# A change to a kernel

A Trainium2 kernel in raw Bass. Each change is traced through the code before it is run; then its result is given, and at the end why.

## The inputs

From the reference program:

~~~python
D_MODEL = 1024
BATCH = 1
SEQ = 256
DEPTH = 2
EPS = 1e-6
SSD_HEAD_DIM = 64
SSD_INNER = D_MODEL
SSD_HEADS = SSD_INNER // SSD_HEAD_DIM
SSD_GROUPS = 2
SSD_STATE = 128
SSD_CONV = 4
SSD_CHUNK = 128
SSD_XBC = SSD_INNER + 2 * SSD_GROUPS * SSD_STATE
MLA_HEADS = D_MODEL // 128
MLA_NOPE = 128
MLA_ROPE = 64
MLA_V = 128
MLA_Q_LORA = D_MODEL // 2
MLA_KV_LORA = D_MODEL // 4
MLA_QBLOCK = 128
ROPE_THETA = 10000.0
GDN_HEAD_K = 128
GDN_HEAD_V = 128
GDN_V_HEADS = D_MODEL // GDN_HEAD_V
GDN_QK_HEADS = GDN_V_HEADS // 2
GDN_CONV = 4
GDN_CHUNK = 64
GDN_QK = GDN_QK_HEADS * GDN_HEAD_K
GDN_VW = GDN_V_HEADS * GDN_HEAD_V
GDN_QKV = 2 * GDN_QK + GDN_VW
N_BRANCH = 3
D_FF = 4 * D_MODEL
IN_SIZES = (SSD_INNER, SSD_XBC, SSD_HEADS, MLA_Q_LORA, MLA_KV_LORA, MLA_ROPE,
            GDN_QKV, GDN_VW, GDN_V_HEADS, GDN_V_HEADS, N_BRANCH * D_MODEL)
GRID_W = 64
CTX_LEN = 256
N_MIXERS = 2
NA_HEADS = 16
NA_HEAD_DIM = D_MODEL // NA_HEADS
WIN_H = 8
WIN_W = 16
HG_HEADS = 8
def setup_inputs(seed=0):
    out = dict(first_inputs(seed))
    for name, value in second_inputs(seed + 1).items():
        if name != "x":
            out[name + "_2"] = value
    return out
def setup_inputs(seed=0):
    import zlib
    import numpy as np
    out = dict(_drawn_inputs(seed))
    spreads = {}
    factors = {'ssd_conv_b': 5.538,
     'ssd_d': 5.605,
     'ssd_norm_g': 3.997,
     'mla_q_norm_g': 8.0,
     'mla_kv_norm_g': 8.0,
     'gdn_norm_g': 7.365,
     'norm1_g_2': 6.145,
     'norm2_g_2': 3.082,
     'na_q_gain_2': 8.0,
     'na_k_gain_2': 8.0,
     'na_rpb_2': 7.372,
     'hg_lower_2': 6.313,
     'hg_norm_g_2': 8.0}
    for name, (base, spread) in spreads.items():
        noise = np.random.default_rng([zlib.crc32(name.encode()), seed]).standard_normal(out[name].shape)
        drawn = base * np.exp(spread * noise) if base else spread * noise
        out[name] = jnp.asarray(drawn.astype(out[name].dtype))
    for name, factor in factors.items():
        out[name] = (out[name] * factor).astype(out[name].dtype)
    return out
~~~

## The kernel

This version passes the check below. Parts that the changes do not touch are left out, as marked.

~~~python
import numpy as np
import concourse.bass as bass
from concourse import mybir
from contextlib import ExitStack
F32 = mybir.dt.float32
F32R = mybir.dt.float32r
AHEAD = 2
POOL_EVERY = 3
I32 = mybir.dt.int32
ALU = mybir.AluOpType
ACT = mybir.ActivationFunctionType
AX = mybir.AxisListType
EPS = 1e-6
T = 256
# ... lines 15 to 35 left out
CONSTS = ["ident", "ones", "tri", "bd64", "btri", "bstrict", "cone0", "cone1", "m0", "causal",
# ... lines 37 to 41 left out
    out, at = {}, 0
# ... lines 43 to 46 left out
class Queue:
    def __init__(self, sem):
        self.sem, self.items, self.n, self.held = sem, [], 0, []
    def __call__(self, fn, waits, signal=True):
        waits = [*self.held, *waits]
        self.held = []
        self.items.append((fn, waits, signal))
# ... lines 54 to 58 left out
    def play(self, eng):
        seen = {}
        for fn, waits, signal in self.items:
            for sem, value in waits:
                if value > seen.get(sem.num, 0):
                    eng.wait_ge(sem, value)
# ... lines 65 to 69 left out
    def tt(self, out, a, b, op, *w):
        return self(lambda e: e.tensor_tensor(out, a, b, op), w)
# ... lines 72 to 75 left out
    def stt(self, out, a, s, b, op0, op1, *w):
        return self(lambda e: e.scalar_tensor_tensor(out=out, in0=a, scalar=s, in1=b, op0=op0, op1=op1), w)
    def cp(self, out, a, *w):
        return self(lambda e: e.tensor_copy(out, a), w)
# ... lines 80 to 83 left out
    def fill(self, out, v, *w):
        return self(lambda e: e.memset(out, v), w)
# ... lines 86 to 90 left out
    def act(self, out, a, func, *w, bias=None, scale=1.0, acc=None):
        def fn(e):
            kw = {}
            if bias is not None:
                kw["bias"] = bias
            if acc is not None:
                kw["accum_out"] = acc
            return e.activation(out, a, func, scale=scale, **kw)
        return self(fn, w)
    def cp(self, out, a, *w):
        return self(lambda e: e.activation(out, a, ACT.Copy), w)
class Tensor(Queue):
    holds = 0
    def mm(self, parts, *w):
        self.holds = self.holds + sum(1 if p[1].dtype == F32R else 2 for p in parts)
        for i, (out, l, r, start, stop) in enumerate(parts):
            t = self(lambda e, o=out, l=l, r=r, s=start, p=stop: e.matmul(o, l, r, start=s, stop=p),
                     w if i == 0 else (), signal=i == len(parts) - 1)
        return t
    def tr(self, parts, ident, *w):
# ... lines 111 to 115 left out
class Machine:
    def __init__(self, nc, ctx, d, plan):
        self.nc, self.ctx, self.d = nc, ctx, d
        self.plan_known = plan is not None
        self.pe, self.dv, self.ac, self.po = (
            c(self.sem(n)) for c, n in ((Tensor, "pe"), (Elementwise, "dv"), (Scalar, "ac"), (Elementwise, "po")))
        self.sp = Queue(self.sem("sp"))
        self.spseen = []
        self.ps = self.pb("ps", [128, 8, 512])
        self.bfree = [[] for _ in range(8)]
        self.bheld = [False] * 8
        self.bi = 0
        base = (nc.sbuf_base + 31) // 32 * 32
        self.slab = self.sb("slab", [128, ARENA])
        self.ring = self.sb("ring", [128, (2 * RAW + HI) * SLOT])
        self.home = base
        self.names = 0
        self.raw = [self.ring[:, i * SLOT:(i + 1) * SLOT] for i in range(2 * RAW)]
        self.raw2 = [self.ring[:, 2 * i * SLOT:2 * (i + 1) * SLOT].rearrange("p (c k n) -> p k c n", c=2, k=8) for i in range(RAW)]
        at = ARENA
        at += 2 * RAW * SLOT
        self.lows2 = [self.rounded(ARENA + 2 * i * SLOT, 2 * SLOT) for i in range(RAW)]
        self.highs2 = [self.rounded(at + 2 * i * SLOT, 2 * SLOT) for i in range(HI // 2)]
        half = lambda v: [a[:, i * SLOT:(i + 1) * SLOT] for a in v for i in range(2)]
        self.low, self.high = half(self.lows2), half(self.highs2)
        self.rsem = [self.sem(f"raw{i}") for i in range(RAW)]
        self.rfree = [[] for _ in range(RAW)]
        self.hfree = [[] for _ in range(HI)]
        self.units = 0
        self.highs = 0
        self.plan, self.starts, self.unit_of = [], [], []
        for chunk in plan or []:
            self.planned(chunk)
        self.asked = []
        self.ready = []
        self.flip = 0
        self.extra = []
    def sem(self, n):
        return self.ctx.enter_context(self.nc.semaphore("s_" + n))
    def sb(self, n, shape, dt=F32):
        return self.ctx.enter_context(self.nc.sbuf_tensor(n, shape, dt))
    def pb(self, n, shape):
        return self.ctx.enter_context(self.nc.psum_tensor(n, shape, F32))
    def rounded(self, at, n):
        self.names += 1
        t = self.nc.alloc_sbuf_tensor_at(f"r{self.names}", [128, n], F32R, offset=self.home + 4 * at)
        return t[:, 0:n]
    def mark(self, n):
        if self.plan_known:
# ... lines 165 to 170 stand in the diff
        return b, self.bfree[b]
    def give(self, b, *tokens):
        self.bfree[b] = list(tokens)
        self.bheld[b] = False
    def barrier(self):
        now = [q.here() for q in (self.pe, self.dv, self.ac, self.po)]
        for q in (self.pe, self.dv, self.ac, self.po):
            q.held = list(now)
        self.extra = list(now)
    def dma(self, out, src, sem, waits=(), count=[0]):
        self.sp.items.append((lambda e: e.dma_start(out, src).then_inc(sem, 16), list(waits), False))
    def planned(self, chunk):
        if chunk[2] % 2 == 0:
            self.starts.append(len(self.plan))
# ... lines 185 to 188 left out
    def fetch(self):
        name, layer, c = self.plan[self.starts[self.units]]
        s = self.units % RAW
        src = self.d[name][layer, c // 2]
        at = 2 * s * SLOT
        self.dma(self.ring[:, at:at + src.shape[1]], src, self.rsem[s], self.rfree[s])
        self.units += 1
    def prepare(self):
        p = len(self.ready)
        name, layer, c = self.plan[p]
# ... lines 199 to 208 left out
        kn = lambda v: v.rearrange("p (k n) -> p k n", n=cols)
# ... lines 210 to 214 left out
        hi, lo = self.high[h][:, 0:n], self.low[i][:, 0:n]
# ... lines 216 to 219 left out
    def weight(self, name, layer, c):
        i = len(self.asked)
        self.asked.append((name, layer, c))
        if not self.plan_known:
            self.planned((name, layer, c))
        while c % 2 == 0 and self.units < min(self.unit_of[i] + RAW, len(self.starts)):
            self.fetch()
        while len(self.ready) < min(i + 1 + AHEAD, len(self.plan)):
            self.prepare()
        return self.ready[i]
    def done(self, w, token):
        self.rfree[w[2]] = [token]
        if w[3] is not None:
            self.hfree[w[3]] = [token]
    def splits(self, dst, src, ws):
        out = []
        for i in range(0, src.shape[1], 2):
# ... lines 237 to 265 stand in the diff
        hi, lo = dst
        t = self.ac.cp(hi, src, *w)
        return self.dv.tt(lo, src, hi.bitcast(F32), ALU.subtract, t, *w)
    def lin(self, *args):
        for _ in self.lins(*args):
            pass
    def lins(self, name, layer, chunks, x, n, evac, w):
        cols = MATS[name][2]
        rows = spans(name)
        per = 512 // n
        tiles = [(c, j) for c in chunks for j in range(cols // 128)]
        wt = None
        for g in range(0, len(tiles), per):
            group = tiles[g:g + per]
            b, fr = self.bank()
            for jj, (c, j) in enumerate(group):
                o = self.ps[:, b, jj * n:(jj + 1) * n]
                cs = slice(j * 128, (j + 1) * 128)
                for r, (k0, k1) in enumerate(rows):
                    if j == 0:
                        wt = self.weight(name, layer, c * len(rows) + r)
                    (wh, wl), tok, _, _ = wt
                    parts = [(o, a[:, k - k0, cs], v[:, k, 0:n], k == 0 and i == 0,
                              k == rows[-1][1] - 1 and i == 2) for k in range(k0, k1)
                             for i, (a, v) in enumerate(((wh, x[0]), (wh, x[1]), (wl, x[0])))]
                    if g + jj == 0:
                        for k in range(k0, k1):
                            t = self.pe.mm(parts[3 * (k - k0):3 * (k - k0) + 3], tok, *fr, w[k])
                    else:
                        t = self.pe.mm(parts, tok, *fr)
                    if j == cols // 128 - 1:
                        self.done(wt, t)
            out = self.ps[:, b, 0:len(group) * n].rearrange("p (a n) -> p a n", n=n)
            self.give(b, *evac(g, len(group), out, t))
            if (tiles[g][0] * len(rows) // 2) != (((tiles[g + per][0]) * len(rows)) // 2 if g + per < len(tiles) else -1):
                yield
    def fill(self, *jobs):
        for job in jobs:
            next(job, None)
# ... lines 305 to 307 left out
    def lint(self, name, layer, chunks, x, blocks, evac, *w):
        k_, _, cols, _ = MATS[name]
        kt = k_ // 128
        at = 0
        both = 2 if cols == 128 else 1
        for c in range(chunks[0], chunks[-1] + 1, both):
            ws = [self.weight(name, layer, c + i) for i in range(both)]
# ... lines 315 to 334 left out
    def copy(self, out, src, *w):
        self.flip ^= 1
        return self.ac.cp(out, src, *w) if self.flip else self.dv.cp(out, src, *w)
    def stats(self, src, nt, per, n, inv, lhs, rs, sq, eps, *w):
        t = self.ac.act(sq[:, 0:nt, 0:n], src, ACT.Square, *w)
        groups = nt // per
        pb = 512 // n
        for g in range(0, groups, pb):
            m = min(pb, groups - g)
            b, fr = self.bank()
            tm = self.pe.mm([(self.ps[:, b, j * n:(j + 1) * n], lhs, sq[:, (g + j) * per + k, 0:n], k == 0,
                              k == per - 1) for j in range(m) for k in range(per)], t, *fr)
            o = rs[:, g:g + m, 0:n]
            t1 = self.ac.act(o, self.ps[:, b, 0:m * n].rearrange("p (a n) -> p a n", a=m), ACT.Ln, tm,
                             bias=eps, scale=inv)
# ... lines 350 to 355 stand in the diff
    def __init__(self, m):
        self.m, self.t, self.at, self.top = m, m.slab, 0, 0
    def pair(self, kt, n):
        out = []
        for _ in range(2):
            ap = self(kt * n)
            out.append(self.m.rounded(self.at - kt * n, kt * n).rearrange("p (k n) -> p k n", k=kt))
        return out
    def __call__(self, *dims):
# ... lines 365 to 368 left out
        self.top = max(self.top, self.at)
# ... lines 370 to 373 left out
def modulation(M, S):
    t0 = M.ac.act(S["silc"], S["cvec"], ACT.Silu, *S["tx"])
    turned = [[], []]
    def turn(layer, g, t):
        b, fr = M.bank()
# ... lines 379 to 384 left out
    def pieces(layer):
        before = None
        for g in range(24):
            ws = [M.weight("ada", layer, 2 * g + j) for j in range(2)]
# ... lines 389 to 403 left out
def first_block(M, A, S):
    pe, dv, ac, po, ps = M.pe, M.dv, M.ac, M.po, M.ps
    C, x = S["c"], S["x"]
    ident = C["ident"]
    ones = C["ones"]
    one = ones[:, 0:1]
    eps = S["eps"]
    tx = S["tx"]
    base = A.at
    ang, kk, r, pos = A(T), A(T), A(T), A(T)
    v0, _ = S["vec1"]
    t = dv.cp(pos, S["pos"], *tx)
    t = dv.ts(ang, pos, v0["inv"], None, ALU.mult, None, t)
    tabs = []
    for tab, shift in ((S["cos"], 0.25), (S["sin"], 0.0)):
        t = dv.ts(kk, ang, 0.15915494309189535, shift, ALU.mult, ALU.add, t)
        t = dv.ts(kk, kk, MAGIC, None, ALU.add, None, t)
        t = dv.ts(kk, kk, MAGIC, None, ALU.subtract, None, t)
        t = dv.stt(r, kk, -TWO_PI_1, ang, ALU.mult, ALU.add, t)
        t = dv.stt(r, kk, -TWO_PI_2, r, ALU.mult, ALU.add, t)
        t = dv.stt(r, kk, -TWO_PI_3, r, ALU.mult, ALU.add, t)
        if shift:
            t = dv.ts(r, r, 1.5707963267948966, None, ALU.add, None, t)
        t = dv.ts(r, r, 3.1415925, -3.1415925, ALU.min, ALU.max, t)
        t = ac.act(tab, r, ACT.Sin, t)
# ... lines 429 to 434 stand in the diff
        xn = A.pair(8, T)
        mixed, gate, y, sq = (A(8, T) for _ in range(4))
# ... lines 437 to 445 stand in the diff
                return tokens
            return M.lins("win", layer, range(4 * chunk, 4 * chunk + 8), xn, T, eg, txn)
        def silus(chunk, dst, tokens):
            def ez(i, m, p, t):
                tokens[:] = [ac.act(dst[:, i:i + m, :], p, ACT.Silu, t)]
                return tokens
            return M.lins("win", layer, range(chunk, chunk + 8), xn, T, ez, txn)
        def branch_out(yop, ty, wname, gate, tg, first, ms=None):
            M.mark("  out " + wname)
            ts = []
            def eo(i, m, p, t):
# ... lines 457 to 459 left out
                t2 = dv.tt(mixed[:, i:i + m, :], mixed[:, i:i + m, :], gate[:, i:i + m, :], ALU.add, t1)
                if ms is not None:
                    t2 = M.split([v[:, i:i + m, :] for v in ms], mixed[:, i:i + m, :], t2)
# ... lines 463 to 467 left out
        def conv(pad, dst, wname, tz, after):
            wv = V[wname]
            def ev(i0, m, p, t):
                tc = ac.cp(pad[:, i0:i0 + m, 3:3 + T], p, t)
                ts = [dv.ts(dst[:, i, :], pad[:, i, 0:T], wv[:, 4 * i:4 * i + 1], None, ALU.mult, None, tc, tz)
                      for i in range(i0, i0 + m)]
                for j in range(1, 4):
                    ts = [dv.stt(dst[:, i, :], pad[:, i, j:j + T], wv[:, 4 * i + j:4 * i + j + 1], dst[:, i, :],
                                 ALU.mult, ALU.add, ts[i - i0]) for i in range(i0, i0 + m)]
                after(i0, m, ts[-1])
                return [tc]
            return ev
        M.mark("small")
        sm, sp, sa, sb_, sc = A(2, 32), A(2, 24), A(2, 24), A(2, 24), A(2, 24)
        smask = A(48)
# ... lines 483 to 493 stand in the diff
        tk = dv.ts(smask.rearrange("p (a b) -> p a b", a=2), sa, 0.01, None, ALU.is_lt, None, te)
        t = dv.pick(sb_.rearrange("p a b -> p (a b)"), smask.bitcast(I32), sc.rearrange("p a b -> p (a b)"), t, tk, tl)
# ... lines 496 to 501 stand in the diff
        Q = ps[:, b, 64:144].rearrange("p (a b) -> p a b", a=5)
        parts = []
        for c in range(2):
            parts += [(P[:, c, 0:16], C["tri"], dA[:, c, 0:16], True, True),
                      (P[:, c, 16:24], C["btri"], dA[:, c, 16:24], True, True),
                      (Q[:, 2 * c, 0:8], C["cone0"], dA[:, c, 16:24], True, True),
                      (Q[:, 2 * c + 1, 0:8], C["cone1"], dA[:, c, 16:24], True, True)]
        parts += [(Q[:, 4, 0:16], ones, dA[:, 0, 0:16], True, True)]
        tm = pe.mm(parts, t, *fr)
        t1 = ac.cp(cum, P, tm)
        t2 = ac.cp(tot[:, 0:4, 0:8], Q[:, 0:4, 0:8], tm)
        t3 = ac.cp(tot[:, 4, :], Q[:, 4, :], tm)
        t4 = ac.act(etot[:, 0:4, 0:8], Q[:, 0:4, 0:8], ACT.Exp, tm)
# ... lines 515 to 530 stand in the diff
        tq = dv.stt(acc[:, 0:4, :], acc[:, 0:4, :], 128 ** -0.5, rs[:, 0:4, :], ALU.mult, ALU.mult, t)
        tk = dv.tt(acc[:, 4:8, :], acc[:, 4:8, :], rs[:, 4:8, :], ALU.mult, t)
        M.finish(job)
        A.at = top
        tsl, tzz = tsl[0], []
        zjob = silus(44, z, tzz)
        qT, kT, vT = acc[:, 0:4, :], acc[:, 4:8, :], acc[:, 8:16, :]
        M.barrier()
# ... lines 539 to 541 left out
        AT, X, XT = (A(16, 128) for _ in range(3))
        Y = mixed.rearrange("p a (b c) -> p (a b) c", c=128)
        BT = gate.rearrange("p a (b c) -> p (a b) c", c=128)
        u, wT = X, BT
        for c in range(2):
            cs = slice(c * 128, c * 128 + 128)
# ... lines 548 to 556 left out
        for c in range(2):
            cs = slice(c * 128, c * 128 + 128)
            for g in range(2):
                p0 = c * 8 + 4 * g
# ... lines 561 to 563 left out
                P = ps[:, b, :].rearrange("p (a b) -> p a b", a=4)
# ... lines 565 to 576 left out
                for j in range(2):
                    h = 2 * g + j
                    parts += [(ps[:, b, j * 256:j * 256 + 128], kT[:, h, cs], kT[:, h, cs], True, True),
                              (ps[:, b, j * 256 + 128:j * 256 + 256], kT[:, h, cs], qT[:, h, cs], True, True)]
                t = pe.mm(parts, tq, tk, *fr)
                P = ps[:, b, :].rearrange("p (j w t) -> p j w t", j=2, w=2)
                D4 = D.rearrange("p (a r) t -> p a r t", r=2)
                t1 = dv.tt(AT[:, p0:p0 + 4, :].rearrange("p (a r) t -> p a r t", r=2), D4,
                           bc(P[:, :, 0:1, :], [128, 2, 2, 128]), ALU.mult, td, t)
                t2 = dv.tt(qkT[:, p0:p0 + 4, :].rearrange("p (a r) t -> p a r t", r=2), D4,
                           bc(P[:, :, 1:2, :], [128, 2, 2, 128]), ALU.mult, td, t)
                M.give(b, t1, t2)
# ... lines 589 to 595 stand in the diff
            if True:
                p0 = c * 8 + 4 * g
                t1 = tat[c, g]
                b, fr = M.bank()
                t = pe.tr([(ps[:, b, j * 128:j * 128 + 128], AT[:, p0 + j, :]) for j in range(4)], ident, t1, *fr)
                A4 = BT[:, p0:p0 + 4, :]
                t = dv.tt(A4, ps[:, b, :].rearrange("p (a b) -> p a b", a=4),
                          bc(beta[:, c, 4 * g:4 * g + 4].unsqueeze(2), [128, 4, 128]), ALU.mult, t, tb)
                M.give(b, t)
                tab[c, g] = t
        for c, g in order:
            if True:
                p0 = c * 8 + 4 * g
                t = tab[c, g]
                A4 = BT[:, p0:p0 + 4, :]
                b, fr = M.bank()
                t1 = pe.tr([(ps[:, b, j * 128:j * 128 + 128], A4[:, j, :]) for j in range(4)], ident, t, *fr)
                t1 = ac.cp(AT[:, p0:p0 + 4, :], ps[:, b, :].rearrange("p (a b) -> p a b", a=4), t1)
                M.give(b, t1)
# ... lines 615 to 652 stand in the diff
        eg = sc[:, :, 0:8]
        eb = sc[:, :, 8:16]
        ed = sc[:, :, 16:24]
        t = ac.act(eg, cum[:, :, 16:24], ACT.Exp)
        teb = dv.tt(eb, eg, beta, ALU.mult, t)
        for c in range(2):
            for half in range(2):
                hp = slice(64 * half, 64 * half + 64)
                t = dv.tt(ed[hp, c, :], tot[hp, 2 * c + half, 0:8], cum[hp, c, 16:24], ALU.subtract)
        ted = ac.act(ed, ed, ACT.Exp, t)
        for c in range(2):
            kv = bc(ktok[:, c, :, :].unsqueeze(2), [128, 4, 2, 128])
            for dst, s, tw, q in ((kbg, eb, teb, dv), (kd, ed, ted, dv)):
                sv = s[:, c, :].rearrange("p (a r) -> p a r", r=2).unsqueeze(3)
                tlast = q.tt(dst[:, 8 * c:8 * c + 8, :].rearrange("p (a r) t -> p a r t", r=2), kv,
# ... lines 668 to 687 left out
        for n in range(4):
# ... lines 689 to 694 left out
            for g in range(2):
                p0 = 8 * c + 4 * g
# ... lines 697 to 706 left out
            if n < 3:
                for g in range(2):
                    p0 = 8 * c + 4 * g
                    b, fr = M.bank()
                    t2 = pe.mm([(ps[:, b, j * 128:j * 128 + 128], kd[hp, p0 + j, :], u[hp, p0 + j, :], True, True)
                                for j in range(4)], tvn[g], tlast, *fr)
                    P = ps[:, b, :].rearrange("p (a b) -> p a b", a=4)
# ... lines 714 to 741 left out
        ty = dv.stt(o, o, V["gn"], z, ALU.mult, ALU.mult, t, *tzz)
        M.barrier()
        A.at = top
        branch_out(o, ty, "wgo", gate1, tg1, True)
        M.barrier()
        A.at = keep
        M.mark("ssd proj")
        z = A(8, T)
        acc = A(12, T)
        top = A.at
        pad = A(12, T + 3)
        tz = po.fill(pad[:, :, 0:3], 0.0)
# ... lines 754 to 758 left out
        ta = tcv[0]
        M.barrier()
        A.at = top
        lat = M.slab[:, ARENA - 8 * T:ARENA].rearrange("p (a b) -> p a b", a=8)
# ... lines 763 to 771 left out
        tl = ac.act(sc[:, 0, 0:16], cum[:, 0, 0:16], ACT.Identity, scale=-1.0)
# ... lines 773 to 795 left out
        for c in range(2):
# ... lines 797 to 811 left out
            if c == 0:
# ... lines 813 to 819 left out
                for g in range(2):
                    b, fr = M.bank()
                    t = pe.mm([(ps[:, b, :], Bt[:, g, :], Xs[:, 512 * g:512 * g + 512], True, True)], tx_, tbt, *fr)
                    th = ac.cp(Hs[:, g, :], ps[:, b, :], t)
                    M.give(b, th)
        for c in range(2):
            cs = slice(c * 128, c * 128 + 128)
            L, te, txd = L2[:, c, :, :], tes[c], txs[c]
            tyt = []
            for g in range(2):
# ... lines 830 to 836 left out
                else:
                    b2, fr2 = M.bank()
                    t2 = pe.mm([(ps[:, b2, :], acc[:, 10 + g, cs], Hs[:, g, :], True, True)], th, *fr2)
# ... lines 840 to 859 left out
        t = M.stats(y, 8, 4, T, 1 / 512, ones, rs, sq, eps, t)
        for g in range(2):
            t = dv.tt(y[:, 4 * g:4 * g + 4, :], y[:, 4 * g:4 * g + 4, :], bc(rs[:, g:g + 1, :], [128, 4, T]), ALU.mult, t)
        ty = dv.tt(y, y, bc(V["sn"].unsqueeze(2), [128, 8, T]), ALU.mult, t)
        M.barrier()
        A.at = keep
        M.finish(latjob)
        M.finish(gjob)
        branch_out(y, ty, "wso", gate, tg2, False)
        M.barrier()
        A.at = keep
        M.mark("mla proj")
        tl = tlat
        qn, kn = A.pair(4, T), A.pair(2, T)
# ... lines 874 to 882 stand in the diff
        M.lint("wuv", layer, range(2), kn, 2, lambda m, c0, p, t: [M.copy(vt[:, m, c0:c0 + 512], p, t)], tk[-1])
        tkk = [ac.here(), dv.here()]
        def rope(a, bb, n, w):
            cs_, sn_ = (bc(S[k].unsqueeze(1), [128, n, T]) for k in ("cos", "sin"))
            m1, m2 = sq[:, 0:n, :], sq[:, 4:4 + n, :]
            t1 = dv.tt(m1, bb, sn_, ALU.mult, *w)
            t2 = dv.tt(m2, a, sn_, ALU.mult, *w)
            t3 = dv.tt(a, a, cs_, ALU.mult, t2)
            t4 = dv.tt(bb, bb, cs_, ALU.mult, t1)
            t3 = dv.tt(a, a, m1, ALU.subtract, t3)
            return dv.tt(bb, bb, m2, ALU.add, t4)
        trk = rope(lat[:, 6:7, :], lat[:, 7:8, :], 1, [*tl, pe.here(), dv.here(), *tabs])
        trq = rope(q12[:, 8:10, :], q12[:, 10:12, :], 2, [*tqq, dv.here()])
        M.barrier()
        M.mark("mla attn")
        scale = 192 ** -0.5
# ... lines 899 to 901 left out
        def scores(i, hp):
# ... lines 903 to 916 left out
            P = ps[:, b, :].rearrange("p (a b) -> p a b", a=2)
# ... lines 918 to 925 left out
            for j in range(2):
                te = ac.act(Pv[:, j, 0:nk], Pv[:, j, 0:nk], ACT.Exp, t1, bias=mx[:, k0 + j:k0 + j + 1],
                            scale=scale, acc=den[:, k0 + j:k0 + j + 1])
# ... lines 929 to 963 left out
        for n in range(len(steps) + 2):
# ... lines 965 to 970 left out
            M.fill(ada if n % 2 else gjob)
        M.finish(gjob)
        ty = ac.here()
        M.barrier()
        A.at = keep
        ms = A.pair(8, T)
        tm = branch_out(y, ty, "wmo", gate, tg3, False, ms)
# ... lines 978 to 988 stand in the diff
        tmp = [A(2, T) for _ in range(3)]
        free = [[] for _ in range(3)]
        def up(i, m, p, t):
            s = (i // 2) % 3
            f = tmp[s]
            t1 = ac.act(f, p, ACT.Relu, t, *free[s])
            t2 = dv.tt(f, f, f, ALU.mult, t1, txn[-1])
            free[s] = [M.split([v[:, i:i + 2, :] for v in hid], f, t2)]
# ... lines 997 to 1011 stand in the diff
def second_block(M, A, S, tx0):
    pe, dv, ac, po, ps = M.pe, M.dv, M.ac, M.po, M.ps
    C, x = S["c"], S["x2"]
    ident, ones, eps = C["ident"], C["ones"], S["eps"]
    LAT, CTX = slice(0, 256), slice(256, 512)
    cases = (LAT, CTX)
    tx = [tx0, *S["tx"]]
    for layer in range(2):
        V, tv = S["vec2"][layer]
        last = layer == 1
        base = A.at
        M.mark("ada")
        mod, A1, A2 = S["mods"][layer], A(8, 2), A(8, 2)
        h = A.pair(8, 512)
        early = A.at
        tmp = A(6144)
        sq = tmp[:, 0:4096].rearrange("p (a b) -> p a b", a=8)
        rs = tmp[:, 4096:6144].rearrange("p (a b) -> p a b", a=4)
        keep = A.at
        M.finish(S["ada"][layer])
# ... lines 1032 to 1053 stand in the diff
            den, mx = A(8, 16), A(8, 16)
            M.lin("nqkv", 0, range(8), h, 512, lambda i, m, p, t: [M.copy(q[:, i:i + m, :], p, t)], th)
            M.lin("nqkv", 0, range(8, 16), h, 512, lambda i, m, p, t: [M.copy(k[:, i:i + m, :], p, t)], th)
            tqk = [ac.here(), dv.here()]
            M.lint("nqkv", 0, range(16, 24), h, 4, lambda m, c0, p, t: [M.copy(vt[:, m, c0:c0 + 256], p, t)], th[-1])
            tvv = [ac.here(), dv.here()]
            M.mark("na norm")
            w = tqk
            for src, gain, f in ((q, "qg", 0.125), (k, "kg", 1.0)):
                for g in range(2):
                    s4 = slice(4 * g, 4 * g + 4)
                    t = M.stats(src[:, s4, :], 4, 1, 512, 1 / 64, C["bd64"], rs, sq, eps, *w)
                    t = dv.tt(src[:, s4, :], src[:, s4, :], rs, ALU.mult, t)
# ... lines 1067 to 1070 left out
            M.barrier()
            M.mark("na attn")
            bias = sq
            oF = h
# ... lines 1075 to 1078 left out
            def scores(i, hp):
                qs = slice(128 * i, 128 * i + 128)
                lat = i < 2
# ... lines 1082 to 1085 left out
                if lat and hp % 4 == 0:
                    M.dma(bv, M.d["rpb"][i, bs], S["bsem"][bs], [*tbw[bs], first])
                    bt[bs] = (S["bsem"][bs], 16 * (i + 1))
# ... lines 1089 to 1093 left out
                for j in range(2):
# ... lines 1095 to 1098 left out
                    if lat:
                        t1 = dv.tt(Pv[:, LAT], ps[:, b, LAT], bv[:, hd % 8, :], ALU.add, t, bt[bs], *tpf[s])
                        t2 = ac.cp(Pv[:, CTX], ps[:, b, CTX], t1, *tpf[s])
# ... lines 1102 to 1125 left out
            def mixed_values(i, hp):
# ... lines 1127 to 1143 left out
                if hp == 7:
                    for g in range(2):
# ... lines 1146 to 1148 left out
                        tof.append(t1)
                        M.give(b, M.split([v[:, 4 * g:4 * g + 4, 128 * i:128 * i + 128] for v in oF],
# ... lines 1151 to 1153 left out
            for n in range(len(steps) + 2):
                if n < len(steps):
                    scores(*steps[n])
                if 1 <= n <= len(steps):
                    turned(*steps[n - 1])
                if n >= 2:
                    mixed_values(*steps[n - 2])
                if n % 2:
                    M.fill(S["ada"][1])
# ... lines 1163 to 1169 stand in the diff
            B, K = A(8, 512), A(8, 512)
            St, AA = A(8, 128), A(8, 2, 256)
            masks = S["trig"][:, 0:480]
            lb, p0_, mm_ = A(32), A(16), A(16)
            g_ = M.slab[:, early - 8192:early - 4096].rearrange("p (a b) -> p a b", a=8)[:, :, CTX]
            tgg = []
            def eg(i, m, p, t):
                tgg[:] = [ac.act(g_[:, i:i + m, :], p, ACT.Silu, t)]
                return tgg
            gjob = M.lins("hin", 0, range(16, 24), h, 256, eg, th)
# ... lines 1180 to 1182 left out
            M.dma(tmp[:, 0:1920], M.d["imask"], S["isem"], [th[-1]])
            tmask = dv.cp(masks.bitcast(mybir.dt.uint8), tmp[:, 0:1920], (S["isem"], 16))
# ... lines 1185 to 1203 left out
            tz = po.fill(tmp[:, 1920:6144], 0.0, th[-1])
            o1 = ones[:, 0:1]
            for dr in range(2):
# ... lines 1207 to 1209 left out
                def ef(i, m, p, t, dr=dr):
                    t1 = ac.act(B[:, i:i + m, :], p, ACT.Sigmoid, t, tmask)
                    t2 = ac.act(K[:, i:i + m, :], p, ACT.Sigmoid, t, scale=-1.0)
# ... lines 1213 to 1218 left out
                job = M.lins("hin", 0, range(24 + 8 * dr, 32 + 8 * dr), h, 512, ef, th)
                rev = slice(None, None, -1)
                def sums(j0):
                    s4 = slice(j0, j0 + 4)
                    t = dv.ts(B[:, s4, :], B[:, s4, :], 1e-19, None, ALU.max, None, tef[-1])
                    t = ac.act(B[:, s4, :], B[:, s4, :], ACT.Ln, t)
                    for j in range(j0, j0 + 4):
                        lat, ctx = B[:, j, LAT], B[:, j, CTX]
# ... lines 1227 to 1289 left out
                def scaled(lv, i):
                    hf = 1 << lv
                    E3, Q3, K3 = sets[i]
                    (eq, ek), (qq, _), (_, kk) = sides(E3, hf), sides(Q3, hf), sides(K3, hf)
                    tq2[i] = po.tt(qq, sides(q[:, 4 * i:4 * i + 4, :], hf)[0], eq, ALU.mult, td[i], tqg, tz, *use[i])
                    tk2[i] = (po if lv % 2 else dv).tt(kk, sides(Kl[:, 4 * i:4 * i + 4, :], hf)[1], ek, ALU.mult, td[i], tk, tz, *use[i])
# ... lines 1296 to 1345 left out
                O = x[:, :, CTX]
                for j in range(0, 8, 2):
                    b, fr = M.bank()
                    parts = []
                    for a in range(2):
                        oo = ps[:, b, 256 * a:256 * a + 256]
                        parts.append((oo, St[:, j + a, :], sets[j // 4][1][:, (j + a) % 4, :], True, dr == 0))
# ... lines 1353 to 1355 left out
                    t = pe.mm(parts, *tq_, tst, *([t1] if dr else []), *fr)
                    P = ps[:, b, :].rearrange("p (a b) -> p a b", a=2)
                    if dr == 0:
                        to = dv.cp(O[:, j:j + 2, :], P, t)
                    else:
                        to = dv.tt(O[:, j:j + 2, :], O[:, j:j + 2, :], P, ALU.add, t)
                    M.give(b, to)
                M.barrier()
            t = M.stats(O, 8, 1, 256, 1 / 128, ones, S["rs8"](A, AA), sq, eps, to)
# ... lines 1365 to 1375 stand in the diff
        tmp2 = [A(per, n) for _ in range(3 * (2 // per))]
        free = [[] for _ in tmp2]
        ta_ = [None] * len(tmp2)
        thid = []
        def up(i, m, p, t):
            c, r = i // 4, i % 4
            s = (c * (2 // per) + (r % 2) // per) % len(tmp2)
            f = tmp2[s]
            if r < 2:
                ta_[s] = ac.act(f, p, ACT.Silu, t, *free[s])
# ... lines 1386 to 1388 left out
            free[s] = [M.split([v[:, at:at + m, :] for v in hid], f, t1)]
# ... lines 1390 to 1393 left out
        tx = [dv.here()]
        A.at = base
        M.barrier()
# ... lines 1397 to 1399 left out
def program(nc, d, out, plan=None):
    with ExitStack() as ctx:
        M = Machine(nc, ctx, d, plan)
        x2 = M.sb("x2", [128, 8, 512])
        cst = M.sb("cst", [128, len(CONSTS), 128])
        o1, n1 = offsets(VEC1)
        o2, n2 = offsets(VEC2)
# ... lines 1407 to 1410 left out
        eps = M.sb("eps", [128, 1])
        cvec, silc = M.sb("cvec", [128, 8, 2]), M.sb("silc", [128, 8, 2])
        row = M.sb("row", [2, 2, 256])
        A = Arena(M)
# ... lines 1415 to 1420 left out
        tx = [(sx, 16 * 7), te]
        C = {k: cst[:, i, :] for i, k in enumerate(CONSTS)}
        vec = lambda v, o, l: {k: v[:, l, a:b] for k, (a, b) in o.items()}
        S = {"c": C, "x": x2[:, :, 0:256], "x2": x2[:, :, :], "eps": eps[:, :], "tx": tx, "pos": posi[:, :],
             "cos": trig[:, 0:T], "sin": trig[:, T:2 * T], "trig": trig[:, :], "vec1": (vec(v1, o1, 0), tx), "vec1b": (vec(v1, o1, 1), tx),
             "vec2": [(vec(v2, o2, l), tx) for l in range(2)], "cvec": cvec[:, :, :], "row": [row[:, i, :] for i in range(2)], "silc": silc[:, :, :], "mods": [mods[:, l, :, :] for l in range(2)],
             "bsem": [M.sem("b0"), M.sem("b1")], "isem": M.sem("im"),
# ... lines 1428 to 1436 left out
        M.sp.items.append((lambda e: e.wait_ge(so, 16), [], False))
# ... lines 1438 to 1455 left out
ARENA = 34432
# ... lines 1457 to 1460 left out
    lev = lambda h: (i // (2 * h) == j // (2 * h)) & (i % (2 * h) < h) & (j % (2 * h) >= h)
# ... lines 1462 to 1483 left out
    win = a["w_in"]
    z, xbc, dt, cq, ckv, kr, qkv, gz, gb, ga, gate = np.split(
        win, np.cumsum([1024, 1536, 16, 512, 256, 64, 2048, 1024, 8, 8]).tolist(), axis=-1)
    r1, r2 = np.tile(kr[..., 0:32], (1, 1, 4)), np.tile(kr[..., 32:64], (1, 1, 4))
    d["win"] = tiled("win", np.concatenate([qkv, xbc, cq, ckv, r1, r2, z, gz, gate], -1))
# ... lines 1489 to 1507 left out
    inv = (10000.0 ** (-np.arange(0, 64, 2, dtype=np.float32) / np.float32(64))).astype(np.float32)
    fn = np.broadcast_to(cols(a["final_norm_g"])[None], (2, 128, 8))
    v1 = {"n1": cols(a["norm1_g"]), "n2": cols(a["norm2_g"]), "cw": taps(a["ssd_conv_w"]), "cb": cols(a["ssd_conv_b"]),
          "gw": taps(a["gdn_conv_w"]), "qn": cols(a["mla_q_norm_g"]), "kn": cols(a["mla_kv_norm_g"]),
          "sn": cols(a["ssd_norm_g"]), "gn": cols(a["gdn_norm_g"]), "sd": cols(np.repeat(a["ssd_d"], 64, -1)),
          "bias": rows(np.concatenate([a["ssd_dt_bias"], a["gdn_dt_bias"]], -1)),
          "alog": rows(np.concatenate([a["ssd_a_log"], a["gdn_a_log"]], -1)), "fn": fn,
          "inv": np.broadcast_to(np.tile(inv, 4)[None, :, None], (2, 128, 1))}
# ... lines 1516 to 1525 left out
    lo = np.clip(c - 8, 0, 48)[:, None]
# ... lines 1527 to 1550 left out
~~~

## The check

Each version is built for the chip and then run in the instruction-level simulator with its race detector on. The run must end, and the outputs must be finite and agree with the reference within bounds. A version can fail by a data race, a semaphore race, a deadlock, NaN or inf, wrong values, a read of memory that it has not written, or a refusal by the build. The simulator fills memory that was never written with NaN and refuses most reads of bytes that still belong to an earlier tile. The race detector takes semaphore waits and drains, with what follows from them, as order. Queue order serves between TensorE's matmuls and transposes, except in the row-tile case below; on another engine it does not order a compute instruction's write after an earlier compute instruction's read, whatever the distance. It also counts as data races, when nothing orders them, two engines on one PSUM bank and 32-partition quadrant, reads included; two matmuls from different row tiles of one tiling mode into one bank and quadrant; and two Pool instructions in which different Q7 cores both read or both write the same 16 partitions, the cores being counted from each operand's start partition. A wait on an engine's compute instruction covers its earlier compute instructions. Most reads of SBUF or PSUM bytes last written under another tensor's name are refused, padding included.

## Change 1, to the kernel above

~~~diff
--- before.py
+++ after.py
@@ -165,6 +165,8 @@
             MARKS.append((n, self.pe.holds))
     def bank(self):
         b = self.bi
+        while self.bheld[b]:
+            b = (b + 1) % 8
         self.bi = (b + 1) % 8
         assert not self.bheld[b]
         self.bheld[b] = True
@@ -237,29 +239,18 @@
             t = self.split([v[:, i:i + 2, 0:src.shape[2]] for v in dst], src[:, i:i + 2, :], *ws)
             out += [t, t]
         return out
-    def norm(self, src, dst, n, inv, gain, shift, lhs, rs, sq, eps, ws):
-        nt = src.shape[1]
-        b, fr = self.bank()
-        for i in range(0, nt, 2):
-            t = self.ac.act(sq[:, i:i + 2, 0:n], src[:, i:i + 2, :], ACT.Square, *ws[i + 1])
-            tm = self.pe.mm([(self.ps[:, b, 0:n], lhs, sq[:, i + k, 0:n], i + k == 0, i + k == nt - 1) for k in range(2)], t, *fr)
-        o = rs[:, 0, 0:n]
-        t = self.ac.act(o, self.ps[:, b, 0:n], ACT.Ln, tm, bias=eps, scale=inv)
-        self.give(b, t)
-        tr = self.ac.act(o, o, ACT.Exp, t, scale=-0.5)
+    def scaled(self, src, dst, n, gain, shift, rs, sq, *w):
         out = []
-        for i in range(nt):
-            f = sq[:, i, 0:n]
-            hi, lo = (v[:, i, 0:n] for v in dst)
+        for i in range(src.shape[1]):
             for c in range(0, n, 256):
                 cs = slice(c, c + 256)
-                t = self.dv.stt(f[:, cs], src[:, i, cs], gain(i, c // 256), rs[:, 0, cs], ALU.mult, ALU.mult, tr, tm)
-                if shift is not None:
-                    sh = shift(i, c // 256)
-                    t = self.ac.act(hi[:, cs], f[:, cs], ACT.Identity, t, bias=sh)
-                    t = self.dv.stt(lo[:, cs], f[:, cs], sh, hi[:, cs].bitcast(F32), ALU.add, ALU.subtract, t)
+                f, hi, lo = sq[:, i, cs], dst[0][:, i, cs], dst[1][:, i, cs]
+                t = self.dv.stt(f, src[:, i, cs], gain(i, c // 256), rs[:, 0, cs], ALU.mult, ALU.mult, *w)
+                if shift is None:
+                    t = self.split((hi, lo), f, t)
                 else:
-                    t = self.split((hi[:, cs], lo[:, cs]), f[:, cs], t)
+                    t = self.ac.act(hi, f, ACT.Identity, t, bias=shift(i, c // 256))
+                    t = self.dv.stt(lo, f, shift(i, c // 256), hi.bitcast(F32), ALU.add, ALU.subtract, t)
             out.append(t)
         return out
     def split(self, dst, src, *w):
@@ -350,6 +341,24 @@
             self.give(b, t1)
         o = rs[:, 0:groups, 0:n]
         return self.ac.act(o, o, ACT.Exp, t1, scale=-0.5)
+class Power:
+    def __init__(self, m, ones, sq, n, nt):
+        self.m, self.ones, self.sq, self.n, self.nt, self.left = m, ones, sq, n, nt, None
+        self.b, self.free = m.bank()
+        self.o = m.ps[:, self.b, 0:n]
+    def add(self, i, src, *w):
+        t = self.m.ac.act(self.sq[:, i:i + 2, 0:self.n], src, ACT.Square, *w)
+        if self.left is not None:
+            self.sum()
+        self.left = (i, t)
+    def sum(self):
+        i, t = self.left
+        return self.m.pe.mm([(self.o, self.ones, self.sq[:, i + k, 0:self.n], i + k == 0, i + k == self.nt - 1)
+                             for k in range(2)], t, *self.free)
+    def root(self, rs, inv, eps):
+        t = self.m.ac.act(rs, self.o, ACT.Ln, self.sum(), bias=eps, scale=inv)
+        self.m.give(self.b, t)
+        return self.m.ac.act(rs, rs, ACT.Exp, t, scale=-0.5)
 def bc(ap, shape):
     return ap.to_broadcast(shape)
 class Arena:
@@ -429,6 +438,7 @@
         tabs.append(t)
     A.at = base
     M.barrier()
+    power = None
     for layer in range(2):
         V, tv = S["vec1"] if layer == 0 else S["vec1b"]
         base = A.at
@@ -437,9 +447,14 @@
         rs = A(8, T)
         keep = A.at
         ada = S["ada"][0]
-        def normed(src, dst, inv, gain, ws):
-            return M.norm(src, dst, T, inv, lambda i, c: gain[:, i:i + 1], None, ones, rs, sq, eps, ws)
-        txn = normed(x, xn, 1 / 1024, V["n1"], [[*tx, *tv]] * 8)
+        def normed(src, dst, inv, gain, sq, rs, power, *w):
+            if power is None:
+                power = Power(M, ones, sq, T, src.shape[1])
+                for i in range(0, src.shape[1], 2):
+                    power.add(i, src[:, i:i + 2, :], *w)
+            t = power.root(rs[:, 0, :], inv, eps)
+            return M.scaled(src, dst, T, lambda i, c: gain[:, i:i + 1], None, rs, sq, t)
+        txn = normed(x, xn, 1 / 1024, V["n1"], sq, rs, power, *tx, *tv)
         def gates(chunk, dst, tokens):
             def eg(i, m, p, t):
                 tokens[:] = [ac.act(dst[:, i:i + m, :], p, ACT.Sigmoid, t)]
@@ -483,11 +498,21 @@
         beta, dA, cum = A(2, 8), A(2, 24), A(2, 24)
         tot, etot = A(5, 16), A(5, 16)
         keep = A.at
+        acc = A(16, T)
+        z = A(8, T)
+        top = A.at
+        pad = A(16, T + 3)
+        tz = po.fill(pad[:, :, 0:3], 0.0)
+        tsl = []
+        def silu(i, m, t):
+            tsl[:] = [ac.act(acc[:, i:i + m, :], acc[:, i:i + m, :], ACT.Silu, t)]
+        job = M.lins("win", layer, range(0, 16), xn, T, conv(pad, acc, "gw", tz, silu), txn)
         M.lint("wsm", layer, [0], xn, 2, lambda m, c0, p, t: [ac.cp(sm[:, m, :], p, t)], txn[-1])
         t = dv.tt(sp, sm[:, :, 0:24], bc(V["bias"].unsqueeze(1), [128, 2, 24]), ALU.add, ac.here())
         ta = ac.act(sa, sp, ACT.Abs, t)
         te = ac.act(sa, sa, ACT.Exp, ta, scale=-1.0)
         tl = ac.act(sb_, sa, ACT.Ln, te, bias=one)
+        M.fill(job)
         t = dv.ts(sc, sa, 1 / 3, -0.5, ALU.mult, ALU.add, te)
         t = dv.tt(sc, sc, sa, ALU.mult, t)
         t = dv.stt(sc, sc, 1.0, sa, ALU.add, ALU.mult, t)
@@ -496,6 +521,7 @@
         t = dv.stt(sp, sp, 0.0, sb_, ALU.max, ALU.add, t)
         ta = ac.act(sc[:, 0, :], V["alog"], ACT.Exp, t)
         t = dv.stt(dA, sp, -1.0, bc(sc[:, 0:1, :], [128, 2, 24]), ALU.mult, ALU.mult, t, ta)
+        M.fill(job)
         tb = ac.act(beta, sm[:, :, 24:32], ACT.Sigmoid)
         b, fr = M.bank()
         P = ps[:, b, 0:48].rearrange("p (a b) -> p a b", a=2)
@@ -515,16 +541,7 @@
         M.give(b, t4)
         ts_ = [t4, tb, t]
         M.mark("gdn proj")
-        acc = A(16, T)
-        z = A(8, T)
-        top = A.at
-        pad = A(16, T + 3)
-        tz = po.fill(pad[:, :, 0:3], 0.0)
-        tsl = []
-        def silu(i, m, t):
-            tsl[:] = [ac.act(acc[:, i:i + m, :], acc[:, i:i + m, :], ACT.Silu, t)]
-        job = M.lins("win", layer, range(0, 16), xn, T, conv(pad, acc, "gw", tz, silu), txn)
-        M.fill(*[job] * 4)
+        M.fill(*[job] * 2)
         tqk = list(tsl)
         M.fill(*[job] * 2)
         t = M.stats(acc[:, 0:8, :], 8, 1, T, 1.0, ones, rs, sq, eps, *tqk)
@@ -589,7 +606,8 @@
                 t2 = po.tt(qkT[:, p0:p0 + 4, :], qkT[:, p0:p0 + 4, :], bc(C["btri"].unsqueeze(1), [128, 4, 128]), ALU.mult, t2)
                 t1 = dv.tt(AT[:, p0:p0 + 4, :], AT[:, p0:p0 + 4, :], bc(C["bstrict"].unsqueeze(1), [128, 4, 128]), ALU.mult, t1)
                 tat[c, g] = t1
-                M.fill(zjob)
+                if c + g < 2:
+                    M.fill(zjob)
         order = [(c, g) for c in range(2) for g in range(2)]
         tab = {}
         for c, g in order:
@@ -615,38 +633,46 @@
                 idb = bc(ident.unsqueeze(1), [128, 4, 128])
                 t = po.tt(X[:, p0:p0 + 4, :], A4, bc(C["m0"].unsqueeze(1), [128, 4, 128]), ALU.mult, t)
                 t = po.tt(X[:, p0:p0 + 4, :], idb, X[:, p0:p0 + 4, :], ALU.subtract, t)
-                t = po.tt(XT[:, p0:p0 + 4, :], AT[:, p0:p0 + 4, :], bc(C["t0"].unsqueeze(1), [128, 4, 128]), ALU.mult, t1)
-                t = po.tt(XT[:, p0:p0 + 4, :], idb, XT[:, p0:p0 + 4, :], ALU.subtract, t)
+                t = dv.tt(XT[:, p0:p0 + 4, :], AT[:, p0:p0 + 4, :], bc(C["t0"].unsqueeze(1), [128, 4, 128]), ALU.mult, t1)
+                t = dv.tt(XT[:, p0:p0 + 4, :], idb, XT[:, p0:p0 + 4, :], ALU.subtract, t)
         M.finish(zjob)
         M.barrier()
         M.mark("gdn inv")
         tX = [[] for _ in range(4)]
         tB = [[] for _ in range(4)]
-        for lev in range(1, 6):
-            for q in range(4):
-                p0 = 4 * q
-                s4 = slice(p0, p0 + 4)
-                eng = po
-                tb4 = eng.tt(BT[:, s4, :], AT[:, s4, :], bc(C[f"t{lev}"].unsqueeze(1), [128, 4, 128]), ALU.mult, *tB[q])
-                b, fr = M.bank()
-                t = pe.mm([(ps[:, b, j * 128:j * 128 + 128], BT[:, p0 + j, :], X[:, p0 + j, :], True, True)
-                           for j in range(4)], tb4, *tX[q], *fr)
-                tB[q] = [t]
-                ty = ac.cp(Y[:, s4, :].rearrange("p a b -> p (a b)"), ps[:, b, :], t, *tX[q])
-                M.give(b, ty)
-                b2, fr2 = M.bank()
-                t2 = pe.mm([(ps[:, b2, j * 128:j * 128 + 128], Y[:, p0 + j, :], XT[:, p0 + j, :], True, True)
-                            for j in range(4)], ty, *fr2)
-                if lev < 5:
-                    b1, fr1 = M.bank()
-                    t1 = pe.mm([(ps[:, b1, j * 128:j * 128 + 128], XT[:, p0 + j, :], Y[:, p0 + j, :], True, True)
-                                for j in range(4)], ty, *fr1)
-                    ta = dv.tt(X[:, s4, :], X[:, s4, :], ps[:, b1, :].rearrange("p (a b) -> p a b", a=4), ALU.subtract, t1)
-                    M.give(b1, ta)
-                    t2 = t1
-                tc = dv.tt(XT[:, s4, :], XT[:, s4, :], ps[:, b2, :].rearrange("p (a b) -> p a b", a=4), ALU.subtract, t2)
-                M.give(b2, tc)
-                tX[q] = [tc, t2]
+        tyy = [None] * 4
+        def below(lev, q):
+            p0 = 4 * q
+            s4 = slice(p0, p0 + 4)
+            tb4 = po.tt(BT[:, s4, :], AT[:, s4, :], bc(C[f"t{lev}"].unsqueeze(1), [128, 4, 128]), ALU.mult, *tB[q])
+            b, fr = M.bank()
+            t = pe.mm([(ps[:, b, j * 128:j * 128 + 128], BT[:, p0 + j, :], X[:, p0 + j, :], True, True)
+                       for j in range(4)], tb4, *tX[q], *fr)
+            tB[q] = [t]
+            tyy[q] = ac.cp(Y[:, s4, :].rearrange("p a b -> p (a b)"), ps[:, b, :], t, *tX[q])
+            M.give(b, tyy[q])
+        def joined(lev, q):
+            p0 = 4 * q
+            s4 = slice(p0, p0 + 4)
+            b2, fr2 = M.bank()
+            t2 = pe.mm([(ps[:, b2, j * 128:j * 128 + 128], Y[:, p0 + j, :], XT[:, p0 + j, :], True, True)
+                        for j in range(4)], tyy[q], *fr2)
+            if lev < 5:
+                b1, fr1 = M.bank()
+                t1 = pe.mm([(ps[:, b1, j * 128:j * 128 + 128], XT[:, p0 + j, :], Y[:, p0 + j, :], True, True)
+                            for j in range(4)], tyy[q], *fr1)
+                ta = dv.tt(X[:, s4, :], X[:, s4, :], ps[:, b1, :].rearrange("p (a b) -> p a b", a=4), ALU.subtract, t1)
+                M.give(b1, ta)
+                t2 = t1
+            tc = dv.tt(XT[:, s4, :], XT[:, s4, :], ps[:, b2, :].rearrange("p (a b) -> p a b", a=4), ALU.subtract, t2)
+            M.give(b2, tc)
+            tX[q] = [tc, t2]
+        levels = [(lev, q) for lev in range(1, 6) for q in range(4)]
+        below(*levels[0])
+        for i, at_ in enumerate(levels):
+            if i + 1 < len(levels):
+                below(*levels[i + 1])
+            joined(*at_)
         M.barrier()
         M.mark("gdn rhs")
         kd, kbg = AT, Y
@@ -874,9 +900,8 @@
         q12, kT, vt = A(12, T), A(8, T), A(2, 1024)
         Pm, PT, ot = A(8, T), A(8, 2, 128), A(8, 128)
         mx, den = A(16), A(16)
-        tq = normed(lat[:, 0:4, :], qn, 1 / 512, V["qn"], [tl] * 4)
-        tk = M.norm(lat[:, 4:6, :], kn, T, 1 / 256, lambda i, c: V["kn"][:, i:i + 1], None, ones, rs[:, 1:2, :],
-                    sq[:, 4:6, :], eps, [tl] * 2)
+        tq = normed(lat[:, 0:4, :], qn, 1 / 512, V["qn"], sq, rs, None, *tl)
+        tk = normed(lat[:, 4:6, :], kn, 1 / 256, V["kn"], sq[:, 4:6, :], rs[:, 1:2, :], None, *tl)
         M.lin("wuq", layer, range(6), qn, T, lambda i, m, p, t: [M.copy(q12[:, i:i + m, :], p, t)], tq)
         tqq = [ac.here(), dv.here()]
         M.lin("wuk", layer, range(2), kn, T, lambda i, m, p, t: [M.copy(kT[:, i:i + m, :], p, t)], tk)
@@ -978,11 +1003,11 @@
         M.mark("wo ffn")
         def res(i, m, p, t):
             t = dv.tt(x[:, i:i + m, :], x[:, i:i + m, :], p, ALU.add, t)
-            tres.extend([[t]] * m)
+            power.add(i, x[:, i:i + m, :], t)
             return [t]
-        tres = []
+        power = Power(M, ones, sq, T, 8)
         M.lin("wo", layer, range(8), ms, T, res, tm)
-        txn = normed(x, xn, 1 / 1024, V["n2"], tres)
+        txn = normed(x, xn, 1 / 1024, V["n2"], sq, rs, power)
         A.at = keep
         hid = A.pair(32, T)
         thid = []
@@ -997,15 +1022,15 @@
             thid.extend(free[s] * 2)
             return [t1]
         M.lin("wup", layer, range(32), xn, T, up, txn)
+        power = Power(M, ones, sq, T, 8)
         M.lin("wdn", layer, range(8), hid, T, res, thid)
         tx = [dv.here()]
         A.at = base
-        M.barrier()
-    base = A.at
-    sq, rs = A(8, T), A(8, T)
-    t = M.stats(x, 8, 8, T, 1 / 1024, ones, rs, sq, eps, *tx)
-    t = dv.tt(x, x, bc(rs[:, 0:1, :], [128, 8, T]), ALU.mult, t)
-    t = dv.tt(x, x, bc(S["vec1"][0]["fn"].unsqueeze(2), [128, 8, T]), ALU.mult, t)
+    t = power.root(rs[:, 0, :], 1 / 1024, eps)
+    for i in range(0, 8, 2):
+        for j in range(i, i + 2):
+            t1 = dv.stt(x[:, j, :], x[:, j, :], S["vec1"][0]["fn"][:, j:j + 1], rs[:, 0, :], ALU.mult, ALU.mult, t)
+    t = t1
     A.at = base
     M.barrier()
     return t
@@ -1032,22 +1057,28 @@
         tmod = dv.here()
         for dst, g, off in ((A1, "n1", 8), (A2, "n2", 32)):
             tmod = dv.stt(dst, mod[:, off:off + 8, :], 1.0, bc(V[g].unsqueeze(2), [128, 8, 2]), ALU.add, ALU.mult, tmod)
-        def modulated(Am, off, n, w):
-            return M.norm(x[:, :, 0:n], h, n, 1 / 1024, lambda i, c: Am[:, i, c:c + 1], lambda i, c: mod[:, off + i, c:c + 1],
-                          ones, rs, sq, eps, w)
-        tnew = []
-        def onto_x(goff, n):
+        def modulated(Am, off, n, power, *w):
+            if power is None:
+                power = Power(M, ones, sq, n, 8)
+                for i in range(0, 8, 2):
+                    power.add(i, x[:, i:i + 2, 0:n], *w)
+            t = power.root(rs[:, 0, 0:n], 1 / 1024, eps)
+            return M.scaled(x[:, :, 0:n], h, n, lambda i, c: Am[:, i, c:c + 1], lambda i, c: mod[:, off + i, c:c + 1],
+                            rs, sq, t, tmod)
+        def onto_x(goff, n, power=None):
             def ev(i, m, p, t):
                 for j in range(m):
                     for case in range(n // 256):
                         s = cases[case]
                         t1 = dv.stt(x[:, i + j, s], p[:, j, s], mod[:, goff + i + j, case:case + 1], x[:, i + j, s],
                                     ALU.mult, ALU.add, t)
-                    tnew.append([t1])
+                if power is not None:
+                    if (i + m) % 2 == 0:
+                        power.add(i + m - 2, x[:, i + m - 2:i + m, 0:n], t1)
                 return [t1]
             return ev
         M.mark("mod1")
-        th = modulated(A1, 0, 512, [[*tx, tmod]] * 8)
+        th = modulated(A1, 0, 512, None, *tx)
         if layer == 0:
             q, k, vt = A(8, 512), A(8, 512), A(4, 1024)
             P4, PT4, ot = A(4, 512), A(4, 512), A(1024)
@@ -1163,7 +1194,8 @@
             to = dv.here()
             M.barrier()
             M.mark("na out")
-            M.lin("no", 0, range(8), oF, 512, onto_x(16, 512), [to] * 8)
+            power = Power(M, ones, sq, 512, 8)
+            M.lin("no", 0, range(8), oF, 512, onto_x(16, 512, power), [to] * 8)
             n = 512
         else:
             q, vt = A(8, 256), A(4, 1024)
@@ -1365,11 +1397,13 @@
             t = dv.tt(O, O, S["rs8"](A, AA), ALU.mult, t)
             to = dv.stt(O, O, V["hn"], g_, ALU.mult, ALU.mult, t, *tgg)
             os_ = [v[:, :, 0:256] for v in h]
-            M.lin("ho", 0, range(8), os_, 256, onto_x(16, 256), M.splits(os_, O, [to]))
+            tos = M.splits(os_, O, [to])
+            power = Power(M, ones, sq, 256, 8)
+            M.lin("ho", 0, range(8), os_, 256, onto_x(16, 256, power), tos)
             n = 256
         A.at = keep
         M.mark("ffn2")
-        th = modulated(A2, 24, n, tnew)
+        th = modulated(A2, 24, n, power)
         A.at = early
         hid = A.pair(22, n)
         per = 512 // n
~~~

### Trace

1. Hunks in order.
- `bank()` skips held banks.
- `norm` becomes `scaled`, whose `sq`, `dst` and `rs` accesses wait on `*w`.
- New class `Power` holds one PSUM bank across a projection, writes squares into `sq` on ScalarE, and sums them on TensorE one pair late.
- First block: `power = None` before the loop; `normed` takes a running `power`.
- `acc`, `z`, `pad`, `po.fill(pad[:, :, 0:3], 0.0)` and the conv `job` move up into "small", with two `M.fill(job)` there and two fewer later.
- `zjob` is filled three times instead of four.
- The XT products move from `po` to `dv`.
- The inversion is split into `below` and `joined`, one step ahead.
- The MLA norms use the new `normed`.
- `res` feeds `power.add`; a second `Power` spans "wdn"; the per-layer `M.barrier()` and the final `stats` tail go.
- Second block: `modulated` and `onto_x` take `power`; "no" and "ho" open one.

2. Held bank. `Power.__init__` calls `m.bank()` and sets `bheld[b] = True`; other callers rotate past it by `while self.bheld[b]`. With one bank held and at most two or three taken by a projection, a free one of eight exists. `root` reads `self.o` in the Ln and then gives the bank with that token. The first sum waits on `*self.free`, and the group opens with start at `i + k == 0` and stops at `nt - 1 = 7`. No other group lands in that 2 KiB bank meanwhile, so its written-bits are not cleared by another first matmul. This place is sound.

3. Power pairs. First trip: `add(0)` squares x[0:2] and leaves (0, t). `add(2)` squares, then sums pair 0; `add(4)` sums pair 2; `add(6)` sums pair 4; `root` calls `sum()` for pair 6. Eight matmuls result. With T=256, `lins` has per = 2, so `res` gets i = 0, 2, 4, 6 with m = 2. With n = 512, per = 1, and `onto_x` adds at i = 1, 3, 5, 7 with pair start 0, 2, 4, 6. The token `t1` is the last DVE write and covers the earlier ones.

4. Does ScalarE overwrite `sq` while DVE still reads it from the previous `scaled`? The Square in `res` waits on the residual `dv.tt`, a later DVE instruction than the last `lo` subtraction, and a wait covers earlier ones. Its TensorE readers from the earlier norm are covered too: that norm's Ln waited on its last sum, on ScalarE itself.

5. Inversion. `below(lev+1, 0)` is issued before `joined(lev, 3)`, but touches quarter 0, whose `tX[0] = [tc, t2]` was set by `joined(lev, 0)`. The copy into Y waits on `*tX[q]`, and for lev < 5, `t2 = t1`, the later of the two TensorE readers of Y. BT is rewritten by `po` after `tB[q]`. The order holds.

6. XT on `dv`: reads `AT` with `t1`, the ScalarE copy, and constants; output and input are SBUF. The second instruction waits on the first. `M.barrier()` follows before use. Legal.

7. "small": conv evacuation writes `acc` through DVE and `pad` through `ac.cp`; the DVE taps wait on `tc, tz`, so within one layer the edge columns are written before being read. Job trips total 1 + 1 + 2 + 2 = 6, as 4 + 2 before.

8. The removed loop barrier. Before, layer 0 ended with `A.at = base` and `M.barrier()`, which put waits on all four engines. Now layer 1 starts with `power.root`, `scaled`, then `tz = po.fill(pad[:, :, 0:3], 0.0)`. Who orders each engine after layer 0?
- TensorE: its own queue order.
- ScalarE: the Ln in `root` waits on `sum()`, issued after every "wdn" matmul, so ScalarE is covered.
- DVE: `scaled` waits on the Exp after that, so it is covered.
- Pool: `fill(self, out, v, *w)` gets no `w`; nothing in `root` or `scaled` (split uses `self.ac` and `self.dv`) is on Pool.
Is a `held` list pending on Pool? The last barrier precedes `ms = A.pair(8, T)`; no barrier is printed from there through the moved fill, and those parts are printed apart from function bodies and weight handling. A held list from that earlier barrier would only name tokens from before the FFN.

9. Do the bytes overlap? In words from the layer's `base`: xn 2 × 2048 = 4096; mixed, gate, y, sq 8192, giving 12288; rs 2048, giving `keep` = 14336. In layer 0, `A.at = keep; hid = A.pair(32, T)` gives hi 14336 to 22528 and lo 22528 to 30720. In layer 1 from the same start: sm 64, five small tiles less sm (sp, sa, sb_, sc) 4 × 48 = 192, smask 48, giving 14640; beta 16, dA 48, cum 48, tot 80, etot 80 = 272, giving 14912. Then acc 4096 to 19008, z 2048 to 21056, pad 16 × 259 = 4144 to 25200. The fill writes three words at 21056 + 259·i: 21056, 21315, 21574, 21833, 22092, 22351 for i = 0..5, all within hid's high half, rows k = 26 to 31; later ones (i = 6 at 22610, up to i = 15 at 24941) lie in the low half. Small padding by the arena would not move pad out of hid.

10. The reader: `M.lin("wdn", layer, range(8), hid, T, res, thid)` multiplies `v[:, k, 0:n]` for every k up to 31, in the last output tile too. So the final TensorE instructions of layer 0 read exactly the words Pool now writes. Both run on separate instruction streams; the Trainium skill's architecture overview says engines run in parallel and meet only through semaphores.

11. Could weight preparation on Pool supply the wait by chance? Its body is left out. What is printed: `prepare` runs for `i + 1 + AHEAD` weights, so when the last "wdn" weight i is asked for, weights up to i + 2 are prepared, and that is queued before weight i's matmuls and before `self.done(wt, t)`. Three weights are live at once, so a high slot's free token comes from an earlier weight than the last. A wait queued then cannot name the token of the last matmuls. No `weight` call stands between them and `po.fill`, since `M.lins` is a generator not yet advanced and `lint("wsm")` comes after the fill. So no Pool wait covers the last readers.

12. Does the first layer escape? There `M.barrier()` before the loop precedes the fill; only the second trip is exposed. The block's final barrier remains.

13. Second block: `modulated` keeps `tmod` in the waits, "no" opens its Power after a barrier, and "ho" opens it after `splits`; `sq` squares wait on a DVE token later than `O`'s statistics. The layer-end `M.barrier()` stays there.

14. Weighing: the uncovered write is the moved-up `po.fill` into `pad` on the second layer, against TensorE reads of `hid` in the first layer's "wdn". It is unordered on every schedule, so the detector should meet it whether or not the values come out damaged; a wrong value could only be a consequence. The forecast is a data race.

Verdict before the run: it fails with a data race (chance of passing: 6 in 100).

### Result

The version failed with a data race.

~~~text
RaceCondition: Single-core race (core 0)
WRITE(slab) without proper synchronization with prior op READ(r21_69) which is PE instruction #5131, but this WRITE is only synchronized with PE instructions through #5129.
Prior Instruction I-6344 :  PE Matmult out=[dt.float32@ps_set+3328:[[4096, 128], [1, 256]]] in=[dt.float32r@r21_69_set:[[8192, 128], [1, 256]], dt.float32r@r5_53_set:[[2048, 128], [1, 128]]] start_tensor_calc=False stop_tensor_calc=False tile_size=(128, 128) tile_position=(0, 0) 
Current Instruction I-27500 :  PL Memset out=[dt.float32@slab_set+21056:[[34432, 128], [259, 16], [1, 3]]] mode=Const constant=0  update:S[s_po]++1
~~~

## Trying a fix

Step 8 found it. Pool's memset at 21056 has no wait; PE #5131 reads r21_69, matching hid's low half from 22528 and pad row 6 at 22610. Pool is synchronized only through #5129. The fill needs a token after "wdn"; `txn[-1]` follows the last `sum()`.

~~~diff
--- before.py
+++ after.py
@@ -503,5 +503,5 @@
         top = A.at
         pad = A(16, T + 3)
-        tz = po.fill(pad[:, :, 0:3], 0.0)
+        tz = po.fill(pad[:, :, 0:3], 0.0, txn[-1])
         tsl = []
         def silu(i, m, t):
~~~

The last `scaled` token on DVE follows Exp, Ln and the final `sum()`, which follows every "wdn" matmul, so Pool now writes after all readers of hid. That norm needs no later Pool work, so no cycle of waits appears, and no space or bank is added. The other engines reach layer 1 through the same chain. The remaining risk is another unordered access hidden behind this race in the later hunks; the printed waits show none. Chance of passing: 87 in 100.

The patched version passed the check.

The run confirms that the wait removes this race; the patched version was not run on a chip. It cures the fault and gives up Pool's overlap with the norm: `txn[-1]` also waits for `scaled`, later than the "wdn" reads require. The cause is wrong where it starts the low half at 22528 and matches it with pad row 6: `keep` is 14912, the low half starts at 23104, and row 8 at 23128 meets its first row. Row 6 at 22610 lies in the high half.

## Why change 1 failed

The race detector's rule decides: Pool's write must be ordered after the TensorE read by a wait or drain, or by what follows from one, and queue order on Pool gives no order against TensorE. The `M.barrier()` at the end of each layer used to hold Pool. The PSUM page says matmuls complete in program order, so the new wait covers the readers. A chip could be harmed: the architecture page has engines meet only through semaphores, so zeros could land in `hid` before it is read.

The trace in hindsight. Steps 8 to 11 decided it: the lost barrier, the overlap, the unwaited Pool write. Step 9 is false in "hi 14336 to 22528 and lo 22528 to 30720": `keep = A.at` stands again after `etot`, so hi runs from 14912 to 23104 and lo to 31296. Hence "rows k = 26 to 31" for i = 0..5 is also false, and so is "later ones (i = 6 at 22610, up to i = 15 at 24941) lie in the low half" for i = 6 and 7: i = 0..7 lie in high rows 24 to 31, and i = 8..15 in low rows 0 to 7. The start 21056 is confirmed.

Step 10's "the final TensorE instructions of layer 0" is inexact: after the last "wdn" matmul, `power.add` still issues the sum of pair 4, which reads `sq`. Step 11 rested partly on the left-out body of `prepare`; the message settles that Pool's waits stopped short of the reader.

To carry over. When a barrier at the end of a loop trip is removed, list each engine's accesses to reused memory in the next trip and find what orders each write after the old readers and writers, and each read after the old writers; here nothing ordered Pool's edge fill after the last readers of `hid`, although ScalarE and DVE were covered through `power.root`.
